# A change to a kernel

A Trainium2 kernel in raw Bass. Each change is traced through the code before it is run; then its result is given, and at the end why.

## The inputs

From the reference program:

~~~python
D_MODEL = 1024
BATCH = 1
SEQ = 2048
DEPTH = 2
DEC_BATCH = 8
DEC_SEQ = 1
PAST_LEN = 4096
PAGE_SIZE = 128
HEAD_DIM = 64
GROUP_W = D_MODEL // 4
CONV_W = GROUP_W
CONV_K = 3
RWKV_W = GROUP_W
RWKV_HEADS = RWKV_W // HEAD_DIM
LORA_W = 64
LORA_A = 64
RWKV_SHIFT_W = 3 * RWKV_W + LORA_W + LORA_A
MLA_HEADS = GROUP_W // HEAD_DIM
Q_RANK = 256
KV_RANK = 128
NOPE_DIM = 64
ROPE_DIM = 32
V_DIM = HEAD_DIM
MLA_W = MLA_HEADS * V_DIM
N_MEM = 256
MEM_HEADS = 4
MEM_W = MEM_HEADS * HEAD_DIM
D_MIX = CONV_W + RWKV_W + MLA_W + MEM_W
IN_SPLITS = (CONV_W, CONV_W, CONV_W, CONV_W, RWKV_SHIFT_W, RWKV_W, Q_RANK, KV_RANK, ROPE_DIM, MLA_W, MEM_W, MEM_W)
D_IN = 4 * CONV_W + RWKV_SHIFT_W + RWKV_W + Q_RANK + KV_RANK + ROPE_DIM + MLA_W + 2 * MEM_W
RWKV_SPLITS = (RWKV_W, RWKV_W, RWKV_W, LORA_W, LORA_A)
Q_BLOCK = 128
RMS_EPS = 1e-6
LNX_EPS = 64e-5
ROPE_BASE = 10000.0
DECAY_SCALE = 0.6065306597
MLA_SCALE = (NOPE_DIM + ROPE_DIM) ** -0.5
NEG_INF = -1e30
~~~

The reference program's inputs, by name, type and shape:

~~~text
x_prompt: float32 [1, 2048, 1024]
x_sample: float32 [8, 1, 1024]
cache_ckv: float32 [2, 320, 128, 128]
cache_krope: float32 [2, 320, 128, 32]
cache_mem_k: float32 [2, 8, 256, 4, 64]
cache_mem_v: float32 [2, 8, 256, 4, 64]
state_conv: float32 [2, 8, 2, 256]
state_rwkv_shift: float32 [2, 8, 896]
state_rwkv: float32 [2, 8, 4, 64, 64]
page_table: int32 [8, 32]
mem_prompt: float32 [1, 256, 1024]
pre_norm_g: float32 [2, 1024]
post_norm_g: float32 [2, 1024]
w_in: float32 [2, 1024, 3360]
w_out: float32 [2, 1024, 1024]
conv_w: float32 [2, 3, 256]
rwkv_mu: float32 [2, 896]
rwkv_w0: float32 [2, 256]
rwkv_w2: float32 [2, 64, 256]
rwkv_a0: float32 [2, 256]
rwkv_a2: float32 [2, 64, 256]
rwkv_k_k: float32 [2, 256]
rwkv_k_a: float32 [2, 256]
rwkv_r_k: float32 [2, 4, 64]
rwkv_lnx_g: float32 [2, 256]
rwkv_lnx_b: float32 [2, 256]
mla_q_norm_g: float32 [2, 256]
mla_w_uq: float32 [2, 256, 384]
mla_kv_norm_g: float32 [2, 128]
mla_w_uk: float32 [2, 128, 4, 64]
mla_w_uv: float32 [2, 128, 4, 64]
mem_norm_g: float32 [2, 1024]
w_mem_k: float32 [2, 1024, 256]
w_mem_v: float32 [2, 1024, 256]
~~~

## The kernel

This version passes the check below. Parts that the changes do not touch are left out, as marked.

~~~python
from contextlib import ExitStack
import concourse.bass as bass
import numpy as np
from concourse import mybir
F32 = mybir.dt.float32
BF16 = mybir.dt.bfloat16
I32 = mybir.dt.int32
ALU = mybir.AluOpType
ACT = mybir.ActivationFunctionType
AX = mybir.AxisListType.X
MULT, ADD, SUB, POW, MAX, MIN = ALU.mult, ALU.add, ALU.subtract, ALU.pow, ALU.max, ALU.min
P = 128
D = 1024
KD = D // P
L = 2
S = 2048
# ... lines 17 to 34 left out
GROUPS = [("wlal", 1792, 128), ("k", 1280, 256), ("r", 1024, 256), ("v", 1536, 256), ("ckv", 2432, 192),
          ("qd", 2176, 256), ("mq", 2848, 256), ("cx", 512, 256), ("cc", 256, 256), ("cb", 0, 256),
          ("cg", 768, 256), ("rg", 1920, 256), ("ag", 2592, 256), ("mg", 3104, 256)]
NG = len(GROUPS)
TILES = [(g, i, 128 * i, min(128, w - 128 * i)) for g, (_, _, w) in enumerate(GROUPS) for i in range((w + 127) // 128)]
NTILES = len(TILES)
BY_ACT = {"wlal", "k", "r", "v", "ckv", "qd", "mq", "cx"}
ACT_TILES = [t for t, x in enumerate(TILES) if GROUPS[x[0]][0] in BY_ACT]
LAST = [max(t for t, x in enumerate(TILES) if x[0] == g) for g in range(NG)]
DVE_TILES = [t for t, x in enumerate(TILES) if GROUPS[x[0]][0] not in BY_ACT]
OUT_ORDER = [0, 1, 4, 5, 6, 7, 2, 3]
PAIRS = [t for t, x in enumerate(TILES) if t < 17 and x[1] == 0 and GROUPS[x[0]][2] == 256]
NPAIR = len(PAIRS)
# ... lines 48 to 66 left out
def loads_of_slot(g):
    return 16 * sum(2 if GROUPS[q][1] == 0 else 1 for q in range(g % 2, g + 1, 2))
# ... lines 69 to 96 left out
class Block:
    def __init__(self, l, block, m=None, e=None):
        self.m, self.e = m, e
        self.l, self.block, self.prompt = l, block, block is not None
        self.px = l * IT + block + 1 if self.prompt else l * IT
        self.ot = l * IT + (block if self.prompt else NB)
        if self.prompt:
            self.it, self.ip, self.tok, self.n, self.tiles = l * NB + block, l * NB + block, block * T, T, 2
        else:
            self.n, self.tiles = NS, 1
        self.ns = NS if block == 0 else 0
        self.unit = l * NS + block - 1 if block else None
        self.steps = 0
        self.turns = self.prompt and block + 1 < NB
        self.last = self.prompt and block + 1 == NB
        self.bank = 0 if self.last else 4
        self.fast = bool(block)
        self.fp = l * (NB - 1) + block - 1 if self.fast else None
class Sig:
    def __init__(self, ctx, nc, name, n, base=0):
        self.h, self.n, self.base = ctx.enter_context(nc.semaphore(name)), n, base
    def at(self, it, k):
        return it * self.n + (k + self.base)
def build_program(nc, a):
    ctx = ExitStack()
    with ctx:
# ... lines 123 to 132 left out
        win = sb("win", [P, 2, KD, 256])
        wout = sb("wout", [P, 2, D])
        wsum = sb("wsum", [P, 2, 3, KD // 2, P])
# ... lines 136 to 224 left out
        winf = win[:, :, :, :].rearrange("p s k n -> p (s k n)")
# ... lines 226 to 294 left out
        s_wi = [sig(f"w_in_loaded{i}", loads_of_slot(NG - 2 + i)) for i in range(2)]
        s_pj = sig("projected", NTILES, base=1)
        s_pa = sig("projection_read", NTILES)
        s_px = sig("pair_first_bank_done", NPAIR)
        s_p1 = sig("pair_first_product_copied", NPAIR)
        s_pp = sig("pair_read", NPAIR)
        s_ws = sig("weight_sums_ready", 4 * NPAIR)
# ... lines 302 to 411 left out
        blk = ctx.enter_context(nc.Block())
        def prompt_loop(eng, body, l):
            for m in range(NB // 2):
                for e in range(2):
                    body(Block(l, m * 2 + e, m, e), m, e)
# ... lines 417 to 435 left out
        def _(sp):
# ... lines 437 to 441 left out
            def memory_loads(l):
                sl = bass.ds(l, 1)
                sp.wait_ge(s_pj.h, s_pj.at(l * NB, 0))
# ... lines 445 to 469 left out
            for l in range(L):
# ... lines 471 to 502 left out
                def block(B):
                    rope_rows(B)
                    for g in range(2 if B.block else 0, NG):
# ... lines 506 to 510 left out
                        if g == 6 and B.turns:
# ... lines 512 to 528 left out
                def in_weights(ip, g):
                    _, c0, w = GROUPS[g]
                    if g < 2:
                        sp.wait_ge(s_pj.h, s_pj.at(ip - 1, LAST[NG - 2 + g] + 1) if ip % NB else s_pj.at(ip, 0))
                    else:
                        sp.wait_ge(s_pj.h, s_pj.at(ip, LAST[g - 2] + 1))
                    w = 160 if GROUPS[g][0] == "ckv" else w
                    src = a["w_in"][sl, :, c0:c0 + w].rearrange("a (k p) n -> p (a k) n", p=P)
                    for k0, k1 in ([(0, KD)] if c0 else [(1, KD), (0, 1)]):
                        sp.dma_start(win[:, g % 2, k0:k1, 0:w], src[:, k0:k1, :]).then_inc(s_wi[g % 2].h, 16)
                def out_weights(it, ip, i):
# ... lines 540 to 542 left out
                    elif i < 4 and last:
                        sp.wait_ge(s_pj.h, s_pj.at(ip, 25))
# ... lines 545 to 552 left out
                def prompt_block(B, m, e):
# ... lines 554 to 562 left out
                    if B.turns:
# ... lines 564 to 569 left out
                    memory_rows(B.unit + 1 if B.block else l * NS, B.it)
# ... lines 571 to 595 left out
                B = Block(l, None)
# ... lines 597 to 614 left out
        def _(pe):
# ... lines 616 to 638 left out
            def tile(B, t, k0=0, k1=KD):
                g, i, c, f = TILES[t]
                bank = tile_bank(t)
                if k0 == 0:
                    if i == 0:
                        pe.wait_ge(s_wi[g % 2].h, s_wi[g % 2].at(B.ip, loads_of_slot(g)))
                    if f == 64:
                        pe.wait_ge(s_kc.h, s_kc.at(B.ip, 1))
                    if B.fast and t in (7, 8):
                        pe.wait_ge(s_pp.h, s_pp.at(B.fp, 2))
                    elif B.fast and t in (17, 18):
                        pe.wait_ge(s_pp.h, s_pp.at(B.fp, NPAIR))
# ... lines 651 to 662 left out
                if f == 64:
                    for k in range(KD):
                        for j in range(2):
                            n = P + j * B.ns
                            last = mm(PP[bank][64 * j:64 * j + 64, 0:n], win[:, g % 2, k, c:c + 64], hT[:, k, j * P:j * P + n], k == 0, k == KD - 1)
                    last.then_inc(s_pj.h, 1)
                    return
                for k in range(k0, k1):
                    last = mm(PP[bank][0:f, 0:T + B.ns], win[:, g % 2, k, c:c + f], hT[:, k, 0:T + B.ns], k == 0, k == KD - 1)
                if k1 == KD:
                    last.then_inc(s_pj.h, 1)
            def pair(B, i):
                t = PAIRS[i]
                g = TILES[t][0]
                w, x, s = win[:, g % 2], hT, wsum[:, (B.fp * NPAIR + i) % 2]
# ... lines 678 to 683 left out
                A = [[w[:, a * halfK:(a + 1) * halfK, f * P:(f + 1) * P] for a in range(2)] for f in range(2)]
                H = [[x[:, a * halfK:(a + 1) * halfK, j * P:(j + 1) * P] for j in range(2)] for a in range(2)]
                pe.wait_ge(s_wi[g % 2].h, s_wi[g % 2].at(B.ip, loads_of_slot(g)))
                if i == 1:
                    pe.wait_ge(s_pa.h, s_pa.at(B.ip, 1))
                elif i in (2, 3, 5):
                    pe.wait_ge(s_pp.h, s_pp.at(B.fp, {2: 1, 3: 3, 5: 4}[i]))
# ... lines 691 to 694 left out
                n = B.fp * NPAIR + i
                product(X, 0, A[0][0], H[0][0])
                product(X, 1, A[0][1], H[1][0])
                if i == 0:
                    pe.wait_ge(s_tc.h, s_tc.at(B.fp, 1))
                pe.wait_ge(s_ws.h, 4 * n + 2)
                product(X, 2, s[:, 0], tsum[:, 1]).then_inc(s_px.h, 1)
                decode(B.unit, t)
                product(Y, 3, A[1][1], tsum[:, 3])
                product(Y, 0, A[1][0], tsum[:, 0])
                pe.wait_ge(s_ws.h, 4 * n + 3)
                product(Y, 1, s[:, 1], tsum[:, 2])
                pe.wait_ge(s_ws.h, 4 * n + 4)
                product(Y, 2, s[:, 2], H[1][1]).then_inc(s_pj.h, 2)
                decode(B.unit, t + 1)
            def project(B):
                if 1 <= B.block <= 5:
                    pe.wait_ge(s_sbk.h, s_sbk.at(B.l, B.block))
                if B.fast:
                    tile(B, 0)
                    decode(B.unit, 0)
# ... lines 716 to 718 left out
                    decode(B.unit, 7)
                    tile(B, 8)
                    lora(B)
                    decode(B.unit, 8)
# ... lines 723 to 794 left out
            def rwkv_chunks(B):
                ip = B.ip
                if B.fast:
                    pe.wait_ge(s_pp.h, s_pp.at(B.fp, 6))
# ... lines 799 to 1033 left out
            def project_out(B):
                w = min(B.n, P)
                if B.turns:
# ... lines 1037 to 1042 left out
                for i0, k in enumerate(OUT_ORDER):
                    if B.turns and i0 == 3:
# ... lines 1045 to 1057 left out
                    if B.last and i0 < 7:
                        decode(B.unit + 1, i0 + 1)
# ... lines 1060 to 1074 left out
            def sample_step(B, i0):
                l = B.l
                if i0 == 1 and B.turns:
# ... lines 1078 to 1223 left out
            for l in range(L):
# ... lines 1225 to 1243 left out
                mm(PP[0][:, 0:NS], shn[:, 0:P], ident[0:NS, 0:NS])
                for i in range(1, 7):
                    tr(PP[0][:, i * NS:(i + 1) * NS], shn[:, i * P:(i + 1) * P], NS)
                for p in range(2):
                    tr(PP[0][:, 64 + 16 * p:80 + 16 * p], cvn[:, p * P:(p + 1) * P], 16)
                for h in range(NH):
                    last = tr(PP[2][0:64, h * P:(h + 1) * P], wukn[:, h * 64:(h + 1) * 64], P)
                last.then_inc(s_wt.h, 1)
                pe.wait_ge(s_wr.h, s_wr.at(l, 1))
                turn_x(l * IT + 1, 1)
                def block(B, m, e):
                    pe.wait_ge(s_hT.h, s_hT.at(B.px, 2))
                    project(B)
                    rwkv_chunks(B)
                    attention(B, l, m, e)
                    attention_out(B)
                    memory(B)
                    project_out(B)
                prompt_loop(lambda: pe, block, l)
                B = Block(l, None)
                unit = l * NS + NS - 1
                decode(unit, 8)
                project_sample(B, 0, (0,))
                decode(unit, 9)
                project_sample(B, 0, (1,))
                project_sample(B, 1, (0, 1))
                decode(unit, 10)
                project_sample(B, 6, (0, 1))
                decode(unit, 11)
                project_sample(B, 7, (0, 1))
                attention_out(B)
                if l + 1 < L:
                    turn_vectors(l + 1)
                pe.wait_ge(s_mix.h, s_mix.at(B.ot, 1))
                for i0 in range(2, 6):
                    project_sample(B, i0, (0, 1))
                if l + 1 < L:
                    turn_memory(l + 1)
        @blk.vector
        def _(v):
            def drain():
                v.drain()
            def scalars(ap, n):
                return ap.unsqueeze(2).broadcast_to([ap.shape[0], ap.shape[1], n])
            def inverse_roots(want, done, last, it, upto, k=1):
                last.then_inc(want.h, k)
                v.wait_ge(done.h, done.at(it, upto))
            def read_vectors(l):
                v.wait_ge(s_vt.h, s_vt.at(l, 1))
                v.tensor_copy(vec[:, :], PP[7][:, 0:NVEC]).then_inc(s_vr.h, 1)
                drain()
            def normalise_memory(l):
                for j in range(2):
                    v.wait_ge(s_mem["ss"].h, s_mem["ss"].at(l, j + 1))
                    last = v.tensor_scalar(st[:, 4 + j:5 + j], st[:, j:j + 1], 1.0 / D, EPS, MULT, ADD)
                    inverse_roots(s_mem["pw"], s_mem["pr"], last, l, j + 1)
                    v.tensor_scalar(memx[:, j, :], memx[:, j, :], st[:, 4 + j:5 + j], None, MULT).then_inc(s_mem["xn"].h, 1)
            def halves(bank, n, parts=P):
                return PP[bank][0:parts, :].rearrange("p (a t) -> p a t", a=2)[:, :, 0:n]
            def take_memory(l):
                v.wait_ge(s_mem["tp"].h, s_mem["tp"].at(l, 2))
                for i in range(4):
                    last = v.tensor_tensor(memT[:, 2 * i:2 * i + 2, :], halves(i, T), scalars(V("mn", 2 * i, 2), T), MULT)
                last.then_inc(s_mem["hT"].h, 1)
            def seen_tiles(B, k):
                v.wait_ge(s_pa.h, s_pa.at(B.ip, k))
            def token_sums(B):
                h = [[hT[:, a * 4:(a + 1) * 4, j * P:(j + 1) * P] for j in range(2)] for a in range(2)]
                v.wait_ge(s_hT.h, s_hT.at(B.px + 1, 2))
                v.wait_ge(s_wou.h, s_wou.at(B.ot, 6))
                v.tensor_tensor(tsum[:, 0], h[0][1], h[0][0], SUB)
                v.tensor_tensor(tsum[:, 2], h[1][1], h[0][1], SUB)
                drain()
# ... lines 1317 to 1337 stand in the diff
                v.wait_ge(s_p1.h, s_p1.at(B.fp, i + 1))
                v.tensor_tensor(dst[:, 0, :].rearrange("p (a t) -> p a t", a=2), X[:, 1:3, :],
                                first[i % 2].unsqueeze(1).broadcast_to([P, 2, P]), ADD)
                drain()
                v.wait_ge(s_pj.h, s_pj.at(B.ip, t + 2))
                v.tensor_tensor(partial, Y[:, 0:2, :], dst[:, 0, P:T].unsqueeze(1).broadcast_to([P, 2, P]), ADD)
                drain()
                v.tensor_tensor(dst[:, 0, P:T], Y[:, 2, :], partial[:, 0, :], ADD)
                v.tensor_tensor(dst[:, 1, 0:P], Y[:, 3, :], partial[:, 1, :], ADD)
                v.tensor_tensor(dst[:, 1, P:T], Y[:, 0, :], partial[:, 1, :], ADD).then_inc(s_pp.h, 1)
                drain()
# ... lines 1349 to 1356 stand in the diff
                cur = pr[:, a0:a1, 1:1 + n]
                d = T3[:, 0:a1 - a0, 0:n]
                v.tensor_copy(halo[:, a0:a1], pr[:, a0:a1, n:n + 1].rearrange("p a o -> p (a o)"))
                v.tensor_tensor(d, pr[:, a0:a1, 0:n], cur, SUB)
                drain()
                v.tensor_tensor(d, d, scalars(V("mu", a0, a1 - a0), n), MULT)
                drain()
                v.tensor_tensor(cur, cur, d, ADD)
                v.tensor_copy(pr[:, a0:a1, 0:1], halo[:, a0:a1].unsqueeze(2)).then_inc(s_shift.h, 1)
                drain()
            def rwkv_prepare(B):
                it, n = B.it, B.n
                kx, rx, vx = (pr[:, i:i + 2, 1:1 + n] for i in (2, 0, 4))
                t1, t2, t3, s_, a_ = (t[:, :, 0:n] for t in (T1, T2, T3, sw, aa))
                shift(B, 6, 7, 1)
                if B.block:
                    decode_operands(B.unit)
                shift(B, 2, 4, 3)
                v.tensor_tensor(t1, kx, scalars(V("kk", 0, 2), n), MULT)
                drain()
                v.tensor_tensor(t2, t1, t1, MULT).then_inc(s_sq.h, 1)
                shift(B, 0, 2, 5)
                if B.block:
                    decode_memory_scores(B.unit)
# ... lines 1381 to 1387 stand in the diff
                v.tensor_scalar(a_, a_, 0.5, 0.5, MULT, ADD)
                drain()
                for p in range(2):
# ... lines 1391 to 1399 stand in the diff
                    seen_tiles(B, 9)
                else:
                    seen_tiles(B, 11)
                v.tensor_tensor(sqn[:, 0, 0:n], ckr[:, 0:n], ckr[:, 0:n], MULT)
# ... lines 1404 to 1409 stand in the diff
                v.wait_ge(s_sqd.h, s_sqd.at(B.it, 2))
# ... lines 1411 to 1417 stand in the diff
                drain()
                for p in range(2):
                    v.tensor_scalar(T2[:, p, 0:n], aa[:, p, 0:n], -1.0, V("ka", p), ADD, MULT)
                drain()
                v.scalar_tensor_tensor(kx, t2, 1.0, kx, ADD, MULT)
                drain()
# ... lines 1424 to 1431 stand in the diff
                drain()
                v.tensor_tensor(b_, b_, eN[:, :, :], MULT)
                v.tensor_tensor(Kt[:, :, :], kx, eN[:, :, :], MULT)
                tt = lambda t: t.rearrange("p a (j t) -> p a j t", j=2)
                v.tensor_tensor(KR[:, :, :, 0, :], tt(T1[:, :, :]), tt(eK[:, :, :]), MULT)
                v.tensor_tensor(KR[:, :, :, 1, :], tt(rx), tt(eP[:, :, :]), MULT).then_inc(s_rt.h, 1)
                drain()
                if B.fast:
                    take_pair(B, 5, cxs)
                    take_pair(B, 6, u[:, :, 2:2 + T])
            def latents(B):
                n = B.n
                v.scalar_tensor_tensor(ckr[:, 0:n], ckr[:, 0:n], V("kn"), sqn[:, 0, 0:n], MULT, MULT)
                for t in range(2):
                    last = v.scalar_tensor_tensor(qd[:, t, 0:n], qd[:, t, 0:n], V("qn", t), sqn[:, 1, 0:n], MULT, MULT)
                last.then_inc(s_qn.h, 1)
                drain()
            def bonus(B):
                n = B.n
                v.wait_ge(s_sqd.h, s_sqd.at(B.it, 3))
                v.tensor_tensor(bon[:, :, 0:n], halves(3, n), pr[:, 4:6, 1:1 + n], MULT).then_inc(s_bor.h, 1)
            def convolve(n, taps, halves=(0, 1)):
                for p in halves:
                    v.tensor_scalar(T3[:, p, 0:n], taps[p][0], V("conv", p), None, MULT)
                    drain()
                    v.scalar_tensor_tensor(T3[:, p, 0:n], taps[p][1], V("conv", 2 + p), T3[:, p, 0:n], MULT, ADD)
                    drain()
                    v.scalar_tensor_tensor(T3[:, p, 0:n], u[:, p, 2:2 + n], V("conv", 4 + p), T3[:, p, 0:n], MULT, ADD)
            def convolution_input(B):
                if not B.fast:
                    seen_tiles(B, 17)
                v.tensor_tensor(u[:, :, 2:2 + T], u[:, :, 2:2 + T], cxs[:, :, :], MULT).then_inc(s_cv.h, 1)
            def rotary(B, part):
                cos, sin = (cs[NOPE:NOPE + RD, i:i + 1, :].broadcast_to([RD, NH, T]) for i in range(2))
                q, x = qr[NOPE:NOPE + RD, :, :], Q96[NOPE:NOPE + RD, :, :]
                if part == 0:
                    v.wait_ge(s_qpr.h, s_qpr.at(B.it, 2))
                    v.tensor_tensor(x, x, sin, MULT)
                    v.tensor_tensor(q, q, cos, MULT)
                    return
                v.tensor_tensor(x, x, q, ADD)
                v.tensor_scalar(keysT[NOPE:NOPE + RD, :, bass.ds(B.tok, T)], krr[:, :].unsqueeze(1).broadcast_to([RD, NH, T]), 1.0, None, MULT)\
                    .then_inc(s_kvd.h, 1)
            def convolution(B, part):
                if part < 2:
                    convolve(T, [[u[:, p, 0:T], u[:, p, 1:1 + T]] for p in range(2)], (part,))
                    return
                v.tensor_copy(u[:, :, 0:2], u[:, :, T:T + 2])
                seen_tiles(B, 19)
                v.tensor_tensor(mix[:, 0:2, :], mix[:, 0:2, :], T3[:, :, :], MULT)
                v.wait_ge(s_ge.h, s_ge.at(B.ip, 1))
                v.scalar_tensor_tensor(sw[:, :, :], sw[:, :, :], 1.0, aa[:, :, :], ADD, MULT)
                drain()
                v.scalar_tensor_tensor(mix[:, 0:2, :], mix[:, 0:2, :], 0.5, sw[:, :, :], MULT, MULT)
            def gate(B, i, g):
                x = mix[:, 2 + 2 * i:4 + 2 * i, :]
                v.wait_ge(s_ge.h, s_ge.at(B.ip, i + 2))
                v.scalar_tensor_tensor(x, g[:, :, :], 1.0, x, ADD, MULT)
            def rotate_keys(B):
                n = B.n
                v.wait_ge(s_cs.h, s_cs.at(B.it, 32))
                v.tensor_tensor(krp[:, 0:n], krp[:, 0:n], cs[0:RD, 1, 0:n], MULT)
                v.tensor_tensor(krr[:, 0:n], krr[:, 0:n], cs[0:RD, 0, 0:n], MULT)
                drain()
                v.tensor_tensor(krr[:, 0:n], krr[:, 0:n], krp[:, 0:n], ADD).then_inc(s_krr.h, 1)
            def rwkv_chunks(B):
                ip = B.ip
                def level_block(lev, j):
                    if lev:
                        v.wait_ge(s_q.h, s_q.at(ip, (lev - 1) * 2 + j + 1))
                    v.tensor_tensor(Om[j], An[j], mlev[:, lev + 1:lev + 2, :].broadcast_to([P, NH, 64]), MULT).then_inc(s_om.h, 1)
                for j in range(2):
                    v.wait_ge(s_gr.h, s_gr.at(ip, j + 1))
# ... lines 1505 to 1523 left out
                    v.tensor_tensor(xi, K("id64").unsqueeze(1).broadcast_to([P, 2 * NH, 64]), xi, SUB).then_inc(s_grr.h, 1)
# ... lines 1525 to 1528 left out
                for lev in range(5):
# ... lines 1530 to 1536 left out
                    for j in range(2):
                        v.wait_ge(s_xx.h, s_xx.at(ip, lev * 2 + j + 1))
                        d = PP[4 + j][:, :].rearrange("p (h t) -> p h t", t=64)
                        if lev < 4:
                            v.tensor_tensor(XI[j][:, 1, :, :], XI[j][:, 1, :, :], d[:, 4:8, :], SUB)
                        v.tensor_tensor(XI[j][:, 0, 0:2, :], XI[j][:, 0, 0:2, :], d[:, 0:2, :], SUB)
                        d = PP[2 * j][:, T:T + P].rearrange("p (h t) -> p h t", t=64)
                        v.tensor_tensor(XI[j][:, 0, 2:4, :], XI[j][:, 0, 2:4, :], d, SUB).then_inc(s_xxr.h, 1)
# ... lines 1545 to 1706 left out
            def sample_prepare(B):
# ... lines 1708 to 1712 left out
                v.tensor_tensor(sT3, shs[:, :, :], raw[:, :, :], SUB)
# ... lines 1714 to 1768 left out
            def sample_states(l, steps):
# ... lines 1770 to 1772 left out
                for i in steps:
                    spread(l, i)
                    v.wait_ge(s_spe.h, s_spe.at(l, SPE["spread"] + i))
                    for q in range(2):
# ... lines 1777 to 1784 left out
                        elif i == 2:
                            v.tensor_tensor(SW, rows, scalars(part, 64), MULT)
                            drain()
                            v.tensor_tensor(SD[q], SD[q], SW, SUB)
# ... lines 1789 to 1843 left out
            def decode_shift(n):
# ... lines 1845 to 1851 left out
                v.tensor_tensor(sd[:, 32:36], sns[:, b, :], PP[7][:, 400:404], SUB)
                v.tensor_tensor(sd[:, 40:48].rearrange("p (t h) -> p t h", t=2), sd[:, 64:72].rearrange("p (t h) -> p t h", t=2),
                                PP[7][:, 404:408].unsqueeze(1).broadcast_to([P, 2, NH]), SUB).then_inc(s_dm2.h, 1)
            def decode_finish(n):
                b = n % NS
                v.wait_ge(s_dvt.h, s_dvt.at(n, 1))
                v.tensor_tensor(fin[:, 0:4], PP[7][:, 384:388], sd[:, 48:52], ADD)
                v.tensor_tensor(fin[:, 4:8], sd[:, 48:52], sck[:, b:b + 1].broadcast_to([P, NH]), MULT)
                v.tensor_copy(mval[:, b, :, :], PP[7][:, 400:404].rearrange("p (a h) -> p a h", a=2))
                v.tensor_copy(fin[:, 8:16], PP[7][:, 388:396])
                drain()
                v.reciprocal(fin[:, 0:4], fin[:, 0:4])
                v.tensor_tensor(fin[:, 4:8], fin[:, 4:8], PP[7][:, 0:NH], ADD)
                v.tensor_tensor(msum[:, b, :, :].rearrange("p a h -> p (a h)"), fin[:, 8:12], fin[:, 12:16], ADD)
                drain()
                v.tensor_tensor(sOT[:, :, b:b + 1], fin[:, 4:8].unsqueeze(2), fin[:, 0:4].unsqueeze(2), MULT)
                drain()
# ... lines 1869 to 1877 left out
                    last = v.scalar_tensor_tensor(mm_, mm_, 0.5, t4, MULT, MULT)
                drain()
                v.tensor_copy(st[:, 47:48], st[:, 46:47]).then_inc(s_mix.h, 1)
            v.memset(st[:, 40:48], 0.0)
            v.memset(X0[:, :, :], 0.0)
            v.memset(SA[:, :, :], 0.0)
            v.memset(QRz[:, :, :], 0.0)
            v.memset(QLz[:, :], 0.0)
            v.memset(dav4[:, :], 0.0)
            drain()
            v.wait_ge(s_const.h, 32)
            for l in range(L):
                if l == 0:
                    read_vectors(0)
                v.memset(pr[:, :, 0:1], 0.0)
                v.memset(u[:, :, 0:2], 0.0)
                v.memset(BD[:, :, :], 0.0)
                drain()
                if l == 0:
                    normalise_memory(0)
                    take_memory(0)
                v.wait_ge(s_mem["kv"].h, s_mem["kv"].at(l, 2))
                for j in range(2):
                    v.tensor_copy(T1[:, j, :], PP[2 + j][:, 0:256])
                    last = v.tensor_copy(memV[:, j, :], PP[2 + j][:, 256:512])
                last.then_inc(s_mem["kvr"].h, 1)
                v.wait_ge(s_mem["kt"].h, s_mem["kt"].at(l, 1))
                v.tensor_copy(memKT[:, :, :], PP[1][:, :].rearrange("p (a m) -> p a m", a=2))
                v.wait_ge(s_wt.h, s_wt.at(l, 1))
                v.tensor_copy(wuq[:, :, :, 96:112], wuq[:, :, :, 80:96])
                v.tensor_copy(wuq[:, :, :, 112:128], wuq[:, :, :, 64:80])
                v.tensor_copy(wukT[:, :, :], PP[2][0:64, :].rearrange("p (h r) -> p h r", h=NH))
                v.tensor_copy(shs[:, :, :], PP[0][:, 0:56].rearrange("p (a b) -> p a b", a=7))
                v.tensor_copy(cvs[:, :, :, :], PP[0][:, 64:96].rearrange("p (a b k) -> p a b k", a=2, b=NS)).then_inc(s_wr.h, 1)
                v.wait_ge(s_mem["out"].h, s_mem["out"].at(l, 64))
                v.tensor_copy(st[:, 47:48], st[:, 46:47])
                drain()
                def block(B, m, e):
                    rwkv_prepare(B)
                    rwkv_chunks(B)
                    attention(B, l, m, e)
                    memory_max(B, 0)
                    memory_max(B, 1)
                    centre(B)
                    gate(B, 1, Kt)
                    memory_norm(B, 0)
                    gate_attention(B)
                    memory_norm(B, 1)
                    variance(B)
                    gate(B, 2, Bp)
                    drain()
                    memory_out(B)
                    rwkv_finish(B)
                    if B.block == 0:
                        sample_latents(B)
                    elif B.block == 1:
                        sample_prepare(B)
                    elif B.block == 2:
                        sample_states(l, (0, 1, 2))
                    elif B.block == 3:
                        sample_states(l, (3, 4))
                    elif B.block == 4:
                        sample_finish(l)
                    elif B.last:
                        v.wait_ge(s_fp.h, s_fp.at(l, 1))
                        v.tensor_copy(fst[0:7, 0:P], PP[6][0:7, 0:P])
                        v.tensor_copy(fst[0:2, P:3 * P], PP[6][0:2, P:3 * P])
                        v.tensor_copy(fst[0:HD, 3 * P:5 * P], PP[7][0:HD, 0:2 * P]).then_inc(s_fpr.h, 1)
                        decode_operands(B.unit + 1)
                        decode_memory_scores(B.unit + 1)
                        decode_max(B.unit + 1)
                        decode_shift(B.unit + 1)
                    if B.block < 5:
# ... lines 1951 to 1957 stand in the diff
                B, n = Block(l, None), l * NS + NS - 1
                decode_finish(n)
                v.tensor_copy(st[:, 47:48], st[:, 46:47]).then_inc(s_otr.h, 1)
                gate_attention(B)
                drain()
                sample_memory(l)
                if l + 1 < L:
                    read_vectors(l + 1)
                    normalise_memory(l + 1)
                    take_memory(l + 1)
                residual(B)
        @blk.scalar
        def _(act):
            ctx.enter_context(nc.allow_non_contiguous_dma(reason="rows of small states"))
            act.wait_ge(s_const.h, 32)
            for l in range(L):
                sl, sn = bass.ds(l, 1), bass.ds(l + 1, 1)
                def memory_squares(l):
                    act.wait_ge(s_mtl.h, s_mtl.at(l, 16))
                    for j in range(2):
                        act.activation(junk[:, j * D:(j + 1) * D], memx[:, j, :], ACT.Square, accum_out=st[:, j:j + 1]).then_inc(s_mem["ss"].h, 1)
                    act.drain()
                if l == 0:
                    memory_squares(0)
                def memory_out():
                    act.wait_ge(s_mem["kvr"].h, s_mem["kvr"].at(l, 1))
                    for j in range(2):
                        act.dma_start(a["mem_k"][sl, j * P:(j + 1) * P, :].rearrange("a m c -> (a m) c"), T1[:, j, :]).then_inc(s_mem["out"].h, 16)
                        act.dma_start(a["mem_v"][sl, j * P:(j + 1) * P, :].rearrange("a m c -> (a m) c"), memV[:, j, :]).then_inc(s_mem["out"].h, 16)
                def rows_of(px):
                    return xfirst if px == l * IT + 1 else xin
                def sum_squares(px, tiles=2, out=flat3(OO)):
                    if px == l * IT + 1:
                        act.wait_ge(s_xf.h, s_xf.at(l, 16))
                    else:
                        act.wait_ge(s_x.h, s_x.at(px, 16))
                    for j in range(tiles):
                        if j:
                            act.drain()
                        act.activation(out[:, 0:D], rows_of(px)[:, j, :], ACT.Square, accum_out=st[:, j:j + 1]).then_inc(s_ss.h, 2 // tiles)
                    act.drain()
                def normalise(px, j, k=1):
                    if j:
                        act.wait_ge(s_xt.h, s_xt.at(px, j))
                    act.wait_ge(s_xr.h, s_xr.at(px, j + k))
                    act.mul(xn[:, :], rows_of(px)[:, j, :], st[:, 4 + j:5 + j]).then_inc(s_xn.h, k)
                def take_h(px, j, cols, k=1, bank=6):
                    act.wait_ge(s_xt.h, s_xt.at(px, j + k))
                    w = cols.stop - cols.start
                    for dt in range(KD):
                        last = act.mul(hT[:, dt, cols], PP[bank + dt // 4][:, (dt % 4) * P:(dt % 4) * P + w], V("pre", dt))
                    last.then_inc(s_hT.h, k)
                def tile_cols(j):
                    return slice(j * P, (j + 1) * P)
                def take_tile(B, t, o):
                    f = TILES[t][3]
                    bank = tile_bank(t)
                    act.wait_ge(s_pj.h, s_pj.at(B.ip, t + 1))
                    if f == 64:
                        if B.ns:
                            act.activation(sproj[0:f, t, :], PP[bank][f:P, P:P + NS], ACT.Copy)
                        for j in range(2):
                            J = slice(j * P, (j + 1) * P)
                            act.activation(krp[:, J], PP[bank][f * j + RD:f * j + 2 * RD, 0:P], ACT.Copy)
                            last = act.activation(o[:, J], PP[bank][f * j:f * j + RD, 0:P], ACT.Copy)
                        last.then_inc(s_pa.h, 1)
                        return
                    if B.ns:
                        act.activation(sproj[0:f, t, :], PP[bank][0:f, T:T + NS], ACT.Copy)
                    tiles = {7: 7, 17: 9}.get(t, 1) if B.fast else 1
                    act.activation(o, PP[bank][0:o.shape[0], 0:T], ACT.Copy).then_inc(s_pa.h, tiles)
                def copy_first(B, i):
                    act.wait_ge(s_px.h, s_px.at(B.fp, i + 1))
                    if i >= 2:
                        act.wait_ge(s_pp.h, s_pp.at(B.fp, i - 1))
                    act.activation(first[i % 2], PP[tile_bank(PAIRS[i])][:, 0:P], ACT.Copy).then_inc(s_p1.h, 1)
                def begin(B):
# ... lines 2035 to 2037 left out
                    def take(name):
                        for t, (g, i, c, f) in enumerate(TILES):
                            if GROUPS[g][0] != name:
                                continue
                            if B.fast and t in PAIRS:
                                copy_first(B, PAIRS.index(t))
                                decode(B.unit, t)
                                decode(B.unit, t + 1)
# ... lines 2046 to 2053 left out
                            if B.block:
                                decode(B.unit, t)
# ... lines 2056 to 2145 left out
                def block(B, m, e):
                    ip = B.ip
                    begin(B)
                    if B.fast:
# ... lines 2150 to 2209 left out
                    if B.turns:
# ... lines 2211 to 2217 left out
                    if B.turns:
# ... lines 2219 to 2275 left out
                    if B.turns:
# ... lines 2277 to 2283 left out
                    elif B.last:
                        for t in range(7):
                            decode(B.unit + 1, t)
# ... lines 2287 to 2305 left out
                    act.activation(seP, ssw, ACT.Exp, scale=-DECAY).then_inc(s_sac.h, 1)
                act.wait_ge(s_vr.h, s_vr.at(l, 1))
                act.mul(nvec[:, 0:2], V("w0", 0, 2), 0.5)
                act.mul(nvec[:, 2:4], V("a0", 0, 2), 0.5)
                act.drain()
                px = l * IT
                act.wait_ge(s_mem["tp"].h, s_mem["tp"].at(l, 2))
                act.wait_ge(s_xfill.h, 16)
                sum_squares(px, 1, junk)
                normalise(px, 0, 2)
                act.wait_ge(s_xn.h, s_xn.at(px, 2))
                sum_squares(px + 1, 2, junk)
                act.wait_ge(s_xt.h, s_xt.at(px, 2))
                normalise(px + 1, 0)
                take_h(px, 0, slice(T, T + NS), 2)
                take_h(px + 1, 0, tile_cols(0), bank=4)
                normalise(px + 1, 1)
                memory_out()
                take_h(px + 1, 1, tile_cols(1))
                prompt_loop(lambda: act, block, l)
                for t in (9, 10):
                    decode(l * NS + NS - 1, t)
                if l + 1 < L:
                    memory_squares(l + 1)
                finish(Block(l, None))
        @blk.gpsimd
        def _(pool):
            pool.memset(zerof[:, :], 0.0)
            pool.memset(mhalf[:, :], -0.5)
            pool.drain()
            pool.wait_ge(s_const.h, 32)
            with nc.allow_non_contiguous_dma(reason="page numbers"):
                for s in range(4):
                    pool.dma_start(pgi[s * NPG:(s + 1) * NPG, :], a["page_table"].rearrange("b n -> n b")).then_inc(s_pg.h, 16)
            pool.wait_ge(s_pg.h, 16 * 4)
            pool.tensor_copy(pgf[:, :], pgi[:, :])
            pool.drain()
            pool.tensor_scalar(pgf[:, :], pgf[:, :], 4.0, K("sub"), MULT, ADD)
            pool.drain()
            def root(want, done, it, n, ap, k=1):
                pool.wait_ge(want.h, want.at(it, n))
                half = mhalf[0:ap.shape[0], :]
                if len(ap.shape) == 3:
                    half = half.unsqueeze(2)
                pool.tensor_tensor(ap, ap, half.broadcast_to(list(ap.shape)), POW).then_inc(done.h, k)
            def x_roots(px, tiles=2):
                k = 2 // tiles
                for j in range(tiles):
                    pool.wait_ge(s_ss.h, s_ss.at(px, j + k))
                    pool.tensor_tensor(st[:, 4 + j:5 + j], st[:, j:j + 1], zerof[:, 0:1], ADD)
                    pool.drain()
                    pool.tensor_scalar(st[:, 4 + j:5 + j], st[:, 4 + j:5 + j], 1.0 / D, EPS, MULT, ADD)
                    pool.drain()
                    pool.tensor_tensor(st[:, 4 + j:5 + j], st[:, 4 + j:5 + j], mhalf[:, :], POW).then_inc(s_xr.h, k)
            def out_roots(B):
                w, k = min(B.n, P), 2 // B.tiles
                for j in range(B.tiles):
                    root(s_pw, s_pr, B.ot, (j + 1) * k, st[0:w, 32 + j:33 + j], k)
            for l in range(L):
                def memory_roots(l):
                    for j in range(2):
                        root(s_mem["pw"], s_mem["pr"], l, j + 1, st[:, 4 + j:5 + j])
                if l == 0:
                    memory_roots(0)
                x_roots(l * IT, 1)
                x_roots(l * IT + 1)
                for q in range(5):
                    pool.tensor_scalar(idf[:, q, :], pgf[:, :], 4.0 if q < 4 else 1.0, float(q % 4), MULT, ADD)
                pool.drain()
                pool.tensor_copy(idc[:, :, :], idf[:, :, :])
                pool.tensor_scalar(pgf[:, :], pgf[:, :], float(NPHYS * 4), None, ADD)
                pool.drain()
                def gather(b, q):
# ... lines 2379 to 2388 stand in the diff
                    for q in range(3):
                        gather(B.block, q)
# ... lines 2391 to 2396 stand in the diff
                        pool.tensor_tensor(sinv, sinv, mhalf[:, :].unsqueeze(2).broadcast_to([P, 2, NS]), POW).then_inc(s_spo.h, 1)
                    out_roots(B)
                prompt_loop(lambda: pool, block, l)
                if l + 1 < L:
                    memory_roots(l + 1)
                out_roots(Block(l, None))
    return nc
_OUTS = [("xres", (L + 1, S + T, D)), ("ckv", (L, S + NS, R)), ("krope", (L, S + NS, RD)),
         ("mem_k", (L, NM, 256)), ("mem_v", (L, NM, 256)), ("conv_p", (L, 2, 256)), ("conv_s", (L, NS, 2, 256)),
         ("shift_p", (L, 896)), ("shift_s", (L, NS, 896)), ("st_p", (L, NH, HD, HD)), ("st_s", (L, NS, NH, HD, HD))]
def kernel(**inputs):
    import concourse.bacc as bacc
    import ml_dtypes
    from concourse.bass_utils import run_bass_kernel_spmd
    nc = bacc.Bacc("TRN2", target_bir_lowering=False, num_devices=1, dynamic_dma_scratch_size=4096)
    arrays = {k: np.ascontiguousarray(x) for k, x in inputs.items()}
    arrays["cst"] = constants()
    arrays["cs"] = rope_tables()
    q, c = np.arange(P)[:, None], np.arange(P)[None, :]
    arrays["fm"] = np.where(c <= q, 0.0, NEG).astype(ml_dtypes.bfloat16)
    args = {k: nc.dram_tensor(f"in_{k}", x.shape, mybir.dt.from_np(x.dtype), kind="ExternalInput").ap()
            for k, x in arrays.items()}
    for k, shape in _OUTS:
        args[k] = nc.dram_tensor(f"out_{k}", shape, F32, kind="ExternalOutput").ap()
    build_program(nc, args)
    r = run_bass_kernel_spmd(nc, [{f"in_{k}": x for k, x in arrays.items()}], core_ids=[0])
    g = {k: r.results[0][f"out_{k}"] for k, _ in _OUTS}
    return (g["xres"][L, :S][None], g["xres"][L, S:S + NS][:, None],
            g["ckv"][:, :S][:, None], g["ckv"][:, S:][:, :, None],
            g["krope"][:, :S][:, None], g["krope"][:, S:][:, :, None],
            g["mem_k"].reshape(L, 1, NM, NH, HD), g["mem_v"].reshape(L, 1, NM, NH, HD),
            g["conv_p"][:, None], g["conv_s"], g["shift_p"][:, None], g["shift_s"],
            g["st_p"][:, None], g["st_s"])
~~~

## The check

Each version is built for the chip and then run in the instruction-level simulator with its race detector on. The run must end, and the outputs must be finite and agree with the reference within bounds. A version can fail by a data race, a semaphore race, a deadlock, NaN or inf, wrong values, a read of memory that it has not written, or a refusal by the build. The simulator fills memory that was never written with NaN and refuses most reads of bytes that still belong to an earlier tile. The race detector takes semaphore waits and drains, with what follows from them, as order. Queue order serves between TensorE's matmuls and transposes, except in the row-tile case below; on another engine it does not order a compute instruction's write after an earlier compute instruction's read, whatever the distance. It also counts as data races, when nothing orders them, two engines on one PSUM bank and 32-partition quadrant, reads included; two matmuls from different row tiles of one tiling mode into one bank and quadrant; and two Pool instructions in which different Q7 cores both read or both write the same 16 partitions, the cores being counted from each operand's start partition. A wait on an engine's compute instruction covers its earlier compute instructions. Most reads of SBUF or PSUM bytes last written under another tensor's name are refused, padding included.

## Change 1, to the kernel above

~~~diff
--- before.py
+++ after.py
@@ -1317,21 +1317,6 @@
                 v.tensor_tensor(tsum[:, 1], h[1][1], tsum[:, 0], SUB)
                 drain()
                 v.tensor_tensor(tsum[:, 3], h[1][0], tsum[:, 1], SUB).then_inc(s_tc.h, 1)
-            def weight_sums(B, i):
-                g, n = TILES[PAIRS[i]][0], B.fp * NPAIR + i
-                w, s, q = win[:, g % 2], wsum[:, n % 2], 4
-                A = [[w[:, a * q:(a + 1) * q, f * P:(f + 1) * P] for a in range(2)] for f in range(2)]
-                v.wait_ge(s_wi[g % 2].h, s_wi[g % 2].at(B.ip, loads_of_slot(g)))
-                if i >= 2:
-                    v.wait_ge(s_pj.h, s_pj.at(B.ip, PAIRS[i - 2] + 2))
-                else:
-                    v.wait_ge(s_pj.h, s_pj.at(B.ip - 1, 17))
-                v.tensor_tensor(A[1][0], A[1][0], A[1][1], ADD).then_inc(s_ws.h, 1)
-                drain()
-                v.tensor_tensor(s[:, 0], A[1][0], A[0][0], SUB).then_inc(s_ws.h, 1)
-                drain()
-                v.tensor_tensor(s[:, 1], A[1][1], s[:, 0], SUB).then_inc(s_ws.h, 1)
-                v.tensor_tensor(s[:, 2], A[0][1], s[:, 0], SUB).then_inc(s_ws.h, 1)
             def take_pair(B, i, dst):
                 t = PAIRS[i]
                 X, Y = (PP[tile_bank(t + a)][:, :].rearrange("p (q t) -> p q t", q=4) for a in range(2))
@@ -1349,8 +1334,6 @@
             def shift(B, a0, a1, seen):
                 n = B.n
                 if B.fast and a1 - a0 == 2:
-                    if seen < 7:
-                        weight_sums(B, seen // 2)
                     take_pair(B, seen // 2 - 1, pr[:, a0:a1, 1:1 + n])
                 else:
                     seen_tiles(B, seen)
@@ -1381,7 +1364,6 @@
                 shift(B, 4, 6, 7)
                 if B.block:
                     decode_max(B.unit)
-                    weight_sums(B, 3)
                     decode_shift(B.unit)
                 v.wait_ge(s_lor.h, s_lor.at(it, 1))
                 v.tensor_scalar(s_, s_, 0.5, 0.5, MULT, ADD)
@@ -1391,9 +1373,6 @@
                     v.tensor_tensor_scan(Ls[:, p, :], K("scan"), sw[:, p, :], 0.0, MULT, ADD)
                 drain()
                 v.tensor_tensor(T3[:, :, :], Ls[:, :, :], sw[:, :, :], SUB).then_inc(s_sg.h, 1)
-                if B.block:
-                    weight_sums(B, 4)
-                    decode_finish(B.unit)
                 if B.fast:
                     v.wait_ge(s_co.h, s_co.at(it, 0))
                     take_pair(B, 3, qd)
@@ -1404,6 +1383,8 @@
                 v.tensor_tensor(sqn[:, 1:3, 0:n], qd[:, :, 0:n], qd[:, :, 0:n], MULT)
                 drain()
                 v.tensor_tensor(sqn[:, 1, 0:n], sqn[:, 1, 0:n], sqn[:, 2, 0:n], ADD).then_inc(s_sq.h, 1)
+                if B.block:
+                    decode_finish(B.unit)
                 rotate_keys(B)
                 v.wait_ge(s_sqd.h, s_sqd.at(it, 1))
                 v.tensor_scalar(t2, halves(6, n), 1e-12, None, ADD)
@@ -1411,7 +1392,6 @@
                 v.tensor_scalar(sqn[:, 0, 0:n], PP[7][:, 0:n], 1.0 / R, EPS, MULT, ADD)
                 v.tensor_scalar(sqn[:, 1, 0:n], PP[7][:, T:T + n], 1.0 / 256, EPS, MULT, ADD).then_inc(s_rw.h, 1)
                 if B.fast:
-                    weight_sums(B, 5)
                     take_pair(B, 4, mq)
                 v.wait_ge(s_rd.h, s_rd.at(it, 1))
                 v.tensor_tensor(t1, t1, t2, MULT)
@@ -1424,8 +1404,6 @@
                 v.tensor_tensor(t2, rx, kx, MULT)
                 drain()
                 v.tensor_tensor(t2, t2, scalars(V("rk", 0, 2), n), MULT).then_inc(s_sq.h, 1)
-                if B.fast:
-                    weight_sums(B, 6)
                 b_ = Bp[:, :, 0:n]
                 v.tensor_tensor(b_, t1, a_, MULT)
                 v.wait_ge(s_dec.h, s_dec.at(it, 1))
@@ -1951,7 +1929,6 @@
                         drain()
                         v.tensor_copy(st[:, 47:48], st[:, 46:47]).then_inc(s_sbk.h, 1)
                     if B.turns:
-                        weight_sums(Block(l, B.block + 1), 0)
                         token_sums(B)
                     residual(B)
                 prompt_loop(lambda: v, block, l)
@@ -2379,10 +2356,31 @@
                     dst, cache, g = (pieces[q], "cache_ckv", 16) if q < 4 else (krg, "cache_krope", 4)
                     pool.indirect_dma_start(dst, None, a[cache].rearrange("l n (g k) r -> (l n g) (k r)", g=g),
                                             bass.IndirectOffsetOnAxis(ap=idc[:, q, b:b + 1], axis=0)).then_inc(s_dg[q].h, 16)
+                def weight_sums(B, i):
+                    g, n = TILES[PAIRS[i]][0], B.fp * NPAIR + i
+                    w, s, q = win[:, g % 2], wsum[:, n % 2], 4
+                    A = [[w[:, a * q:(a + 1) * q, f * P:(f + 1) * P] for a in range(2)] for f in range(2)]
+                    pool.wait_ge(s_wi[g % 2].h, s_wi[g % 2].at(B.ip, loads_of_slot(g)))
+                    if i >= 2:
+                        pool.wait_ge(s_pj.h, s_pj.at(B.ip, PAIRS[i - 2] + 2))
+                    else:
+                        pool.wait_ge(s_pj.h, s_pj.at(B.ip - 1, 17))
+                    pool.tensor_tensor(A[1][0], A[1][0], A[1][1], ADD).then_inc(s_ws.h, 1)
+                    pool.drain()
+                    pool.tensor_tensor(s[:, 0], A[1][0], A[0][0], SUB).then_inc(s_ws.h, 1)
+                    pool.drain()
+                    pool.tensor_tensor(s[:, 1], A[1][1], s[:, 0], SUB).then_inc(s_ws.h, 1)
+                    pool.tensor_tensor(s[:, 2], A[0][1], s[:, 0], SUB).then_inc(s_ws.h, 1)
                 def block(B, m, e):
+                    if B.fast:
+                        weight_sums(B, 1)
+                        weight_sums(B, 2)
                     pool.wait_ge(s_wi[0].h, s_wi[0].at(B.ip, loads_of_slot(4)))
                     pool.tensor_copy(win[:, 0, :, 160:176], win[:, 0, :, 144:160])
                     pool.tensor_copy(win[:, 0, :, 176:192], win[:, 0, :, 128:144]).then_inc(s_kc.h, 1)
+                    if B.fast:
+                        for i in range(3, NPAIR):
+                            weight_sums(B, i)
                     if B.turns:
                         x_roots(B.px + 1)
                     pool.wait_ge(s_y.h, s_y.at(B.ip, 4))
@@ -2391,6 +2389,8 @@
                     pool.wait_ge(s_mo.h, s_mo.at(B.ip, 1))
                     gather(B.block, 3)
                     gather(B.block, 4)
+                    if B.turns:
+                        weight_sums(Block(l, B.block + 1), 0)
                     step = {0: SDV["roots"], 1: SDV["key_roots"], 4: SDV["variance"]}
                     if B.block in step:
                         pool.wait_ge(s_sdv.h, s_sdv.at(l, step[B.block]))
~~~

### Trace

1. Hunks in order.
 - 1317: vector `weight_sums` is deleted (`win`, `wsum`, waits on `s_wi` and `s_pj`, increments of `s_ws`).
 - 1349, 1381: calls for i = 1, 2 and for i = 3 are removed from the vector queue.
 - 1391: `weight_sums(B, 4)` is removed, and `decode_finish(B.unit)` leaves its place before `take_pair(B, 3, qd)`.
 - 1404: `decode_finish(B.unit)` is inserted after the `sqn[:, 1]` addition that increments `s_sq`, before `rotate_keys`.
 - 1411, 1424, 1951: calls for i = 5, 6 and for the next block's 0 are removed.
 - 2379: `weight_sums` is defined on Pool, called with 1, 2 before the `ckv` column copies, 3 to 6 after them, and 0 of the next block after `gather(B.block, 4)`.

2. Indices. `TILES` gives wlal 0, k 1-2, r 3-4, v 5-6, ckv 7-8, qd 9-10, mq 11-12, cx 13-14, cc 15-16. `PAIRS` is [1, 3, 5, 9, 11, 13, 15] and `NPAIR` is 7. Pool's order is 0 (end of the previous block), 1, 2, 3, 4, 5, 6, so the four increments per call still reach 4n+4 in order of n. PE waits for 4n+2, 4n+3 and 4n+4. For fp = 0, i = 0 these are 2, 3, 4; for i = 3 they are 14, 15, 16; for i = 6 they are 26, 27, 28. One engine produces all of them, so the meaning of each value is kept.

3. Could Pool overwrite a `wsum` slot that PE still reads? Slot n % 2 was used by n-2. For i = 2 the wait is `s_pj.at(B.ip, 3)`, the end of pair 0; for i = 6 it is 13, the end of pair 4. For i = 0 and 1 it is `at(B.ip - 1, 17)`, the end of pair 6 of the previous block, which covers pair 5 as well. Closed by those waits.

4. Could the in-place `A[1][0]` addition collide with PE reads or with a reload? PE reads `A[1][0]` in `product(Y, 0, ...)` after `pe.wait_ge(s_ws.h, 4 * n + 2)`. The first products read only `A[0][0]` and `A[0][1]`, which Pool does not write. The slot's reload waits for `s_pj` of the pair, which PE raises after waiting for 4n+4. Closed. Pool drains stand between the addition, `s[:, 0]` and its readers. All operands start at partition 0, so each Q7 core keeps its own 16 partitions. The operands are SBUF, legal for Pool.

5. Could Pool's new order deadlock? Call 2 needs group 3 loaded and pair 0 done. The `ckv` copy then needs group 4, loaded after `LAST[2] + 1` = 5, the end of pair 1, whose sums are already made. `s_kc` is needed only by tile 8. Call 3 needs group 5, loaded after 7, the end of pair 2. Call 4 needs group 6, loaded after 9, tile 8, which follows `s_kc`. Call 6 needs group 8, loaded after `LAST[6] + 1` = 13. `x_roots` now comes later; its consumer is `normalise` for the next block, whose exact place in the scalar block is left out. No cycle appears in the printed lines.

6. Which orders leave the vector queue? `token_sums` loses the preceding wait for `s_pj.at(B.ip, 17)`. In a fast block `take_pair(B, 6, ...)` has already waited for `s_pj.at(B.ip, 17)`; in block 0 `seen_tiles(B, 19)` follows those tiles. `tsum` is therefore free of PE reads. Closed.

7. Next the moved `decode_finish`. It waits `s_dvt.at(n, 1)` and reads `PP[7][:, 384:388]`, `PP[7][:, 400:404]`, `PP[7][:, 388:396]` and `PP[7][:, 0:NH]`. Bank 7 is 512 fp32 columns. Shortly after, the vector queue waits `s_sqd.at(B.it, 2)` and reads `PP[7][:, 0:n]` and `PP[7][:, T:T + n]`, with n = T = 256: columns 0-255 and 256-511. These are the sums of squares that PE makes from `sqn`. PE's write therefore covers columns 0-3 and 384-403, the very columns that `decode_finish` reads.

8. What ordered that write after the reads before the change? `decode_finish` ran ahead of `take_pair(B, 3, qd)`, the `sqn` products and `.then_inc(s_sq.h, 1)`. PE has to wait for that second `s_sq` before it reads `sqn[:, 1]`, and a wait on an engine's compute instruction covers its earlier compute instructions. The old order is complete.

9. What orders it after the change? The increment of `s_sq` now comes first; `decode_finish` follows. PE may pass its `s_sq` wait, then write bank 7 while the vector queue still reads the decode columns. Could another signal hold PE? Pair 5 waits for `s_pp` 4, raised by `take_pair(B, 3)`, before `decode_finish`. The next `s_pp` comes from `take_pair(B, 4)`, after the vector wait for `s_sqd` 2, so PE cannot be waiting for it there. Pool's `s_ws` no longer carries any vector progress. `rotate_keys` raises `s_krr` after `decode_finish`, but it concerns the rotary keys and not `sqn`.

10. Does `decode_finish` signal by itself? None of its printed instructions increments a semaphore, and at the layer's end a separate `v.tensor_copy(...).then_inc(s_otr.h, 1)` follows it to announce its completion. PE's lines around the sums are left out, so an extra wait there cannot be excluded, but under the old order none was needed.

11. Does `s_dvt` help? It orders PE's decode products before the vector reads, the opposite direction from the one required. If PE passes `s_sq` early, its matmul writes and the vector reads are in bank 7 and the same quadrants at once. The Trainium skill's PSUM page states that such TensorE-write and VectorE accesses collide and are not arbitrated, and asks for guarding by bank and quadrant. First occurrence: block 1, layer 0, where `B.block` and `B.fast` first hold.

12. Weighing. The sums' move to Pool is covered by `s_wi`, `s_pj`, `s_ws` and drains. The moved `decode_finish` loses its only printed ordering against the bank 7 sums. Wrong decode values could follow as well, but the detector would meet the unordered access first. The forecast is a data race on PSUM bank 7.

Verdict before the run: it fails with a data race (chance of passing: 12 in 100).

### Result

The version failed with a data race.

~~~text
PsumBankConflict: PSUM bank conflict (core 0): PE WRITE(bank7) and the earlier DVE READ(bank7) both use PSUM bank 7, partitions 0-31, and nothing orders them: the earlier instruction is DVE instruction #332 and engine PE is only synchronized with DVE instructions through #326.
Prior Instruction I-23550 : DVE TensorTensor out=[dt.float32@fin_set+4:[[48, 128], [1, 4]]] in=[dt.float32@fin_set+4:[[48, 128], [1, 4]], dt.float32@bank7_set:[[512, 128], [1, 4]]] op=AluOpType.add 
Current Instruction I-2571 :  PE Matmult wait:S[squares_ready]>=5 out=[dt.float32@bank7_set:[[512, 128], [1, 256]]] in=[dt.float32@mix_set+1280:[[2048, 128], [1, 256]], dt.float32@cst_set+256:[[1481, 128], [1, 128]]] start_tensor_calc=True stop_tensor_calc=True tile_size=(128, 128) tile_position=(0, 0) 
~~~

## Trying a fix

Step 9 found this. PE's Matmult on `squares_ready` >= 5 writes bank 7; DVE #332 is `decode_finish`'s addition of `PP[7][:, 0:NH]`, past #326. The reads must precede the second `s_sq` increment again, so only that moved call goes back; the sums stay on Pool.

~~~diff
--- before.py
+++ after.py
@@ -1374,4 +1374,6 @@
                 drain()
                 v.tensor_tensor(T3[:, :, :], Ls[:, :, :], sw[:, :, :], SUB).then_inc(s_sg.h, 1)
+                if B.block:
+                    decode_finish(B.unit)
                 if B.fast:
                     v.wait_ge(s_co.h, s_co.at(it, 0))
@@ -1384,6 +1386,4 @@
                 drain()
                 v.tensor_tensor(sqn[:, 1, 0:n], sqn[:, 1, 0:n], sqn[:, 2, 0:n], ADD).then_inc(s_sq.h, 1)
-                if B.block:
-                    decode_finish(B.unit)
                 rotate_keys(B)
                 v.wait_ge(s_sqd.h, s_sqd.at(it, 1))
~~~

`decode_finish` again precedes the `sqn` addition whose increment PE awaits, so its bank 7 reads are ordered before the sums. No count changes, and the place is the one that passed before. The remaining risk is the Pool move: PE's `s_ws` waits no longer prove vector progress, and a left-out PE write may have relied on that. The later `x_roots` is a smaller risk. Each printed `take_pair` has its own waits, so a pass is more likely. Chance of passing: 75 in 100.

The patched version passed the check.

The passing run bears out the cause and confirms both hunks together; the patched version was not run on a chip. The patch cures the fault: every bank 7 read of `decode_finish` is again ordered before the sums. It gives up the change's later place for that call, so the `s_sq` increment again waits behind it. The weight sums stay on Pool. Other places before the final `sqn` addition would give the same order, and so would a PE wait, before the sums, on a signal raised after the reads; the try's "must precede" is too strict. No run here tested the PE wait.

The try's sentence that PE's `s_ws` waits "no longer prove vector progress" is too wide. Call 5 waits for `s_pj` 11 of its block, which PE raises after its own wait for `s_pp` 3, so some vector progress still follows from `s_ws`. What is lost is the proof that the vector queue has reached the old places of the calls.

## Why change 1 failed

The rule that decides the case is the check's: a wait on an engine's compute instruction covers its earlier compute instructions, and not its later ones. Before change 1, `decode_finish` stood ahead of the second `s_sq` increment of the block, so PE's wait on that increment covered the bank 7 reads.

On a chip. The Trainium skill's PSUM page says a TensorE write and a VectorE read on one bank and quadrant raise `PSUM_COLLISION`, are not arbitrated, and mostly give the reader wrong data. Whether the two overlap in time on a chip is not run.

The trace in hindsight. The forecast was right. Steps 8 and 9 decided it. Step 8 holds, and so does the conclusion of step 9.

Two steps are false in a detail. Step 9 says that Pool's `s_ws` "no longer carries any vector progress"; it still carries what Pool's waits bring, such as `s_pp` 3 through `s_pj`, but nothing as late as `decode_finish`. Step 7 calls "columns 0-3 and 384-403" "the very columns that `decode_finish` reads"; the reads are 0-3, 384-395 and 400-403, so 396-399 are not read.

Steps 7 to 10 inferred the PE squares code, which is left out. The message settles it for the product into columns 0-255 and for its wait; the product into columns 256-511 stays inferred from the vector queue's reads. The patched version keeps the weight sums on Pool and passes, which settles for the simulator the doubts in steps 3 to 6, the unseen `normalise` place in step 5 included.

To carry over. When code that reads or writes a PSUM bank is moved past an increment on its own engine, check whether that increment was what released another engine's access to the same bank, and whether any other wait still orders the two. Compare by bank and quadrant.
